# A change to a kernel

A Trainium2 kernel in raw Bass. Each change is traced through the code before it is run; then its result is given, and at the end why.

## The inputs

From the reference program:

~~~python
D_MODEL = 1024
BATCH = 1
SEQ = 512
DEPTH = 1
DEC_BATCH = 1
DEC_SEQ = 1024
PAST_LEN = 128
HEAD_DIM = 64
N_Q_A = 8
N_KV_A = 2
GROUP_A = N_Q_A // N_KV_A
N_HEADS_B = 8
WIDTH_A = N_Q_A * HEAD_DIM
WIDTH_B = N_HEADS_B * HEAD_DIM
MIX_WIDTH = WIDTH_A + WIDTH_B
KV_WIDTH_A = N_KV_A * HEAD_DIM
IN_PROJ_WIDTH = WIDTH_A + 2 * KV_WIDTH_A + 3 * WIDTH_B
Q_BLOCK = 128
GRID_W = 64
ROPE_AXIS_DIM = HEAD_DIM // 2
ROPE_THETA = 10000.0
NA_KH = 8
NA_KW = 16
D_FF = 2816
CONV_W = 3
PLE_DIM = 256
EPS = 1e-6
kernel_name = "hymba_gqa_natten_convffn_ple_encoder"
_drawn_inputs = setup_inputs
def setup_inputs(seed: int = 0) -> dict:
    key = jax.random.key(seed)
    ks = jax.random.split(key, 24)
    f32 = jnp.float32
    def nrm(k, shape, scale):
        return jax.random.normal(k, shape, f32) * scale
    def gain(k, shape):
        return 1.0 + 0.05 * jax.random.normal(k, shape, f32)
    return {
        "x_prompt": nrm(ks[0], (BATCH, SEQ, D_MODEL), 1.0),
        "x_sample": nrm(ks[1], (DEC_BATCH, DEC_SEQ, D_MODEL), 1.0),
        "p_prompt": nrm(ks[2], (DEPTH, BATCH, SEQ, PLE_DIM), 1.0),
        "p_sample": nrm(ks[3], (DEPTH, DEC_BATCH, DEC_SEQ, PLE_DIM), 1.0),
        "attn_norm": gain(ks[4], (DEPTH, D_MODEL)),
        "w_in": nrm(ks[5], (DEPTH, D_MODEL, IN_PROJ_WIDTH), D_MODEL ** -0.5),
        "q_norm_a": gain(ks[6], (DEPTH, HEAD_DIM)),
        "k_norm_a": gain(ks[7], (DEPTH, HEAD_DIM)),
        "rpb_b": nrm(ks[8], (DEPTH, N_HEADS_B, 2 * NA_KH - 1, 2 * NA_KW - 1), 0.1),
        "out_norm_a": gain(ks[9], (DEPTH, WIDTH_A)),
        "out_norm_b": gain(ks[10], (DEPTH, WIDTH_B)),
        "w_out": nrm(ks[11], (DEPTH, MIX_WIDTH, D_MODEL), MIX_WIDTH ** -0.5),
        "ffn_norm": gain(ks[12], (DEPTH, D_MODEL)),
        "w_up": nrm(ks[13], (DEPTH, D_MODEL, 2 * D_FF), D_MODEL ** -0.5),
        "conv_w": nrm(ks[14], (DEPTH, CONV_W, 2 * D_FF), CONV_W ** -0.5),
        "conv_b": nrm(ks[15], (DEPTH, 2 * D_FF), 0.02),
        "w_down": nrm(ks[16], (DEPTH, D_FF, D_MODEL), D_FF ** -0.5),
        "ple_norm": gain(ks[17], (DEPTH, D_MODEL)),
        "w_ple_gate": nrm(ks[18], (DEPTH, D_MODEL, D_MODEL), D_MODEL ** -0.5),
        "w_ple": nrm(ks[19], (DEPTH, PLE_DIM, D_MODEL), PLE_DIM ** -0.5),
        "final_norm": gain(ks[20], (D_MODEL,)),
    }
def setup_inputs(seed=0):
    import zlib
    import numpy as np
    out = dict(_drawn_inputs(seed))
    spreads = {}
    factors = {'conv_b': 4.965, 'ple_norm': 21.724}
    for name, (base, spread) in spreads.items():
        noise = np.random.default_rng([zlib.crc32(name.encode()), seed]).standard_normal(out[name].shape)
        drawn = base * np.exp(spread * noise) if base else spread * noise
        out[name] = __import__('jax').numpy.asarray(drawn.astype(out[name].dtype))
    for name, factor in factors.items():
        out[name] = (out[name] * factor).astype(out[name].dtype)
    return out
~~~

## The kernel

This version passes the check below. Parts that the changes do not touch are left out, as marked.

~~~python
from contextlib import ExitStack
import numpy as np
import concourse.bass as bass
from concourse import mybir
F32 = mybir.dt.float32
F32R = mybir.dt.float32r
ALU = mybir.AluOpType
ACT = mybir.ActivationFunctionType
AXX = mybir.AxisListType.X
P = 128
D = 1024
KT = D // P
TP, TS = 512, 1024
T = TP + TS
GT = 512
G = T // GT
# ... lines 17 to 19 left out
FF = 2816
NJ = FF // P
PLE = 256
EPS = 1e-6
GRID = 64
# ... lines 25 to 29 left out
N_OUT = 8
N_FF = 3 * NJ
N_PLE = 12
OUT0 = N_IN
FF0 = OUT0 + N_OUT
PLE0 = FF0 + N_FF
# ... lines 36 to 42 left out
NA_ROWS, NA_COLS, VROWS = 8, 16, 4
# ... lines 44 to 62 left out
def build(nc, a):
    ctx = ExitStack()
    with ctx:
# ... lines 66 to 68 left out
        KB = 1024
# ... lines 70 to 98 left out
        NH = c("NH", [KT, T], F32R)
        NL = c("NL", [KT, T], F32R)
# ... lines 101 to 104 left out
        H = c("H", [KT, T])
# ... lines 106 to 162 left out
        rstd_h = c("rstd_h", [T])
# ... lines 164 to 169 left out
        ca = c("ca", [T])
        cg = c("cg", [T])
# ... lines 172 to 176 left out
        acc_g = nc.alloc_sbuf_tensor_at("acc_g", [P, 2, GT], F32, offset=X0 + 6 * KB)
# ... lines 178 to 182 left out
        PH, PL = [PH0, PH1], [PL0, PL1]
        ps = ctx.enter_context(nc.psum_tensor("ps", [P, 8, GT], F32))
# ... lines 185 to 189 left out
        def cols(g, n=GT):
            return slice(g * n, (g + 1) * n)
# ... lines 192 to 196 left out
        w_done = sem("w_done")
# ... lines 198 to 216 left out
        def split_hi(act, n, slot, scaled):
            if scaled is None:
                act.wait_ge(w_ld[slot], landed(n, slot))
            else:
                act.wait_ge(w_sc, scaled)
            at_least(act, w_done, n - 1)
            nc.scalar.activation(WH[:, slot, :], raw[:, slot, :], ACT.Copy).then_inc(w_hi, 1)
        def split_lo(dve, n, slot):
            dve.wait_ge(w_hi, n + 1)
            nc.vector.tensor_tensor(WL[:, slot, :], raw[:, slot, :], WH[:, slot, :].bitcast(F32),
                                    ALU.subtract).then_inc(w_lo, 1)
# ... lines 228 to 231 left out
        def project(out, slot, g, ks=range(KT), first=True, last=True):
            for k in ks:
                mm = three_pass(out, WH[:, slot, cols(k, P)], WL[:, slot, cols(k, P)],
                                NH[:, k, cols(g)], NL[:, k, cols(g)], first and k == ks[0], last and k == ks[-1])
            return mm
        st_mm, st_std, st_r, st_bc, st_ok = (sem(f"st_{x}") for x in ("mm", "std", "r", "bc", "ok"))
# ... lines 238 to 244 left out
        def rms_std(act, call, n, bank):
            act.wait_ge(st_mm, call)
            nc.scalar.activation(tok_std[:, 0:n], ps[:, bank, 0:n], ACT.Sqrt, bias=eps[:, 0:1]).then_inc(st_std, 1)
        def rms_recip(dve, call, n):
            dve.wait_ge(st_std, call)
            nc.vector.reciprocal(tok_r[:, 0:n], tok_std[:, 0:n]).then_inc(st_r, 1)
        def rms_spread(pe, call, b, number, bank, free=None):
            pe.wait_ge(st_r, call)
            if free is not None:
                pe.wait_ge(st_ok, free)
# ... lines 255 to 258 left out
        def rms_row(act, number, bank, dst):
            act.wait_ge(st_bc, number)
            nc.scalar.activation(dst, ps[:, bank, :], ACT.Copy).then_inc(st_ok, 1)
# ... lines 262 to 284 left out
        def group_ready(eng, n, g):
            if g == 2:
                eng.wait_ge(w_done, n + 1)
# ... lines 288 to 291 left out
        def signal_group(mm, g):
            mm.then_inc(p_rdy if g < 2 else w_done, 1)
# ... lines 294 to 374 left out
        def s1_tensor(pe):
# ... lines 376 to 395 left out
            def first_body():
# ... lines 397 to 415 left out
                mm.then_inc(w_done, 1)
# ... lines 417 to 421 left out
                mm.then_inc(w_done, 1)
                sums(2)
                spread(2)
                pe.wait_ge(st_ok, G)
# ... lines 426 to 445 left out
        def s1_scalar(act):
# ... lines 447 to 452 left out
            nc.scalar.activation(warm[:], warm[:], ACT.Copy).then_inc(begun, 1)
# ... lines 454 to 457 left out
            def x_split(g):
                for k in range(KT):
                    act.wait_ge(x_ld[k], 16 * (g + 1))
                    nc.scalar.activation(NH[:, k, cols(g)], xst[:, k, :], ACT.Copy).then_inc(x_hi, 1)
# ... lines 462 to 497 left out
            def body(i):
# ... lines 499 to 516 left out
                if i == 3:
                    act.wait_ge(mk_ld, 16)
                    nc.scalar.activation(mask_r[:], mask_in[:], ACT.Copy).then_inc(mk_hi, 1)
# ... lines 520 to 533 left out
            nc.scalar.activation(blk_r[:], blk[:], ACT.Copy).then_inc(blk_ok, 1)
# ... lines 535 to 538 left out
        def s1_vector(dve):
            def x_low(g):
                for k in range(KT):
                    dve.wait_ge(x_hi, KT * g + k + 1)
                    nc.vector.tensor_tensor(NL[:, k, cols(g)], xst[:, k, :], NH[:, k, cols(g)].bitcast(F32),
                                            ALU.subtract).then_inc(x_lo, 1)
                    if g == 0:
                        for n in range(2):
                            first_part_ready(dve, k_hi, w_hi, n, k)
                            part = cols(k, P)
                            nc.vector.scalar_tensor_tensor(WL[:, n, part], raw[:, n, part], gains[:, 0, k:k + 1],
                                                           WH[:, n, part].bitcast(F32), ALU.mult,
                                                           ALU.subtract).then_inc(w_lo if k == KT - 1 else k_lo, 1)
# ... lines 552 to 555 left out
            def square_low(i, g):
                dve.wait_ge(q_sq, (i * 3 + g) * 2 + 2)
                nc.vector.tensor_tensor(qsl[:, g % 2, :], qsq[:, g % 2, :], qsh[:, g % 2, :].bitcast(F32), ALU.subtract).then_inc(q_low, 1)
# ... lines 559 to 565 left out
            def rotary(i, g):
# ... lines 567 to 577 left out
                nc.vector.tensor_tensor(oq[:, cols(g)], qt[:, 0, :], qt[:, 1, :], ALU.add).then_inc(q_fin, 1)
            def low_head(i, g):
                dve.wait_ge(h_hi, 3 * i + g + 1)
                nc.vector.scalar_tensor_tensor(oql[:, cols(g)], oq[:, cols(g)], -QSCALE if i < NA_TILES - 1 else 1.0,
                                               oqh[:, cols(g)].bitcast(F32), ALU.mult, ALU.subtract).then_inc(h_lo, 1)
            def low_plain(i, slot, g):
# ... lines 584 to 587 left out
                if PART[i, slot] == "q":
                    nc.vector.scalar_tensor_tensor(low, whole, -QSCALE, high.bitcast(F32), ALU.mult, ALU.subtract).then_inc(HALF_LO[slot], 1)
                else:
                    nc.vector.tensor_tensor(low, whole, high.bitcast(F32), ALU.subtract).then_inc(HALF_LO[slot], 1)
            def out_plain(i, g, slot):
# ... lines 593 to 595 left out
                bank = ps[:, 3 * slot + g, :]
                dst = (ob if slot else oa)[:, cols(g)]
                r = rstd[:, cols(g)]
                if PART[i, slot] == "q":
                    dst = dst.rearrange("p (t r c) -> p r t c", r=NA_ROWS, c=NA_COLS)
                    bank, r = (x.rearrange("p (r t c) -> p r t c", r=NA_ROWS, c=NA_COLS) for x in (bank, r))
                elif ROW[i, slot] > NA_TILES:
                    dst = dst.rearrange("p (b c r) -> p b r c", c=GRID, r=VROWS)
                    bank, r = (x.rearrange("p (b r c) -> p b r c", r=VROWS, c=GRID) for x in (bank, r))
                nc.vector.tensor_tensor(dst, bank, r, ALU.mult).then_inc(HALF_EV[slot], 1)
# ... lines 606 to 646 left out
            dve.wait_ge(st_ok, 1)
# ... lines 648 to 651 left out
            dve.wait_ge(st_ok, 2)
            out_a(0, 1)
            out_plain(0, 1, 1)
            dve.wait_ge(st_ok, 3)
# ... lines 656 to 742 left out
        def new_values(kind, p, m, after, values_b, mine=range(VBLOCKS)):
# ... lines 744 to 807 left out
        def s2_pool(pool):
# ... lines 809 to 825 left out
            def add(half, p, g):
# ... lines 827 to 829 left out
                nc.gpsimd.tensor_tensor(v, v, sqo[:], ALU.add).then_inc(o_acc, 1)
# ... lines 831 to 982 left out
        def s2_scalar(act):
            def values(p, s):
                act.wait_ge(t_rdy[0], fills("A", p, ("V", s)))
                nc.scalar.activation(VA[s][:, 0:6, :], value_src(0), ACT.Copy).then_inc(t_free[0], 1)
            def values_b(p, block):
                act.wait_ge(v_rdy, value_fills(p, block) + 1)
                dst, src = value_part(block)
                nc.scalar.activation(dst, src, ACT.Copy).then_inc(v_free, 1)
# ... lines 991 to 996 left out
            def turned(kind, p, m, b):
                _, w = window(kind, m)
                act.wait_ge(t_rdy[b], fills(kind, p, ("T", m)))
                if kind == "B":
                    nc.scalar.activation(turned_dst_b(m, w), turned_src(b, len(key_blocks(w))), ACT.Copy).then_inc(t_free[b], 1)
                else:
                    src = turned_src(b, len(split_blocks(w)[b]))
                    nc.scalar.activation(turned_dst(PA, m, w, b), src, ACT.Copy).then_inc(t_free[b], 1)
            def spread_copy(p, b):
                act.wait_ge(r_rdy, p * 6 + b + 1)
                nc.scalar.activation(rspread[:], ps[:, RBANK, 0:2 * P], ACT.Copy).then_inc(o_copy, 1)
            def out_copy(p, b):
# ... lines 1009 to 1011 left out
                nc.scalar.activation(osum[cols(s, DH), :], ps[DH:P, PVBANK, :], ACT.Copy).then_inc(o_copy, 1)
# ... lines 1013 to 1053 left out
        def s2_vector(dve):
# ... lines 1055 to 1087 left out
            def out(kind, p, b):
# ... lines 1089 to 1101 left out
                nc.vector.tensor_tensor(osum[rows, :], ps[0:DH, PVBANK, :], osum[rows, :], ALU.add).then_inc(o_sum, 1)
# ... lines 1103 to 1140 left out
        e_cen, e_tap, e_gl, e_mul, e_hi, e_lo, e_rdy, e_add, f_sq, f_acc, f_hi, f_lo = (
            sem(x) for x in ("e_cen", "e_tap", "e_gl", "e_mul", "e_hi", "e_lo", "e_rdy", "e_add", "f_sq", "f_acc", "f_hi", "f_lo"))
        p_ld, p_hi, p_lo = sem("p_ld"), sem("p_hi"), sem("p_lo")
        acc_zero3, pl_rdy, gt_rdy, g_t, g_sig, g_mul, g_up, g_sq, g_acc, y_dve, y_pool, y_act, warmed = (
            sem(x) for x in ("acc_zero3", "pl_rdy", "gt_rdy", "g_t", "g_sig", "g_mul", "g_up", "g_sq", "g_acc", "y_dve", "y_pool", "y_act", "warmed"))
        CALL4, ROW4 = G + 2, G + 6
        CALL5, ROW5 = CALL4 + G, ROW4 + G
        CALL6, ROW6 = CALL5 + G, ROW5 + G
        def group_sums(pe, call, acc, g, bank):
            if g:
                pe.wait_ge(st_std, call + g - 1)
            for j in range(4):
                mm = nc.tensor.matmul(ps[:, bank, 4 * g + j:4 * g + j + 1], acc[:, cols(j, P)], ones_d[:, 0:1], start=True, stop=True)
            mm.then_inc(st_mm, 1)
        def group_std(act, call, g, bank):
            act.wait_ge(st_mm, call + g)
            nc.scalar.activation(tok_std[:, 4 * g:4 * g + 4], ps[:, bank, 4 * g:4 * g + 4], ACT.Sqrt, bias=eps[:, 0:1]).then_inc(st_std, 1)
        def group_recip(dve, call, g):
            dve.wait_ge(st_std, call + g)
            nc.vector.reciprocal(tok_r[:, 4 * g:4 * g + 4], tok_std[:, 4 * g:4 * g + 4]).then_inc(st_r, 1)
        def s3_sync(sp):
            for k in range(KT):
                sp.wait_ge(oh_lo, (G - 1) * KT + k + 1)
                nc.sync.dma_start(H[:, k, :], a["xT"][cols(k, P), :]).then_inc(x_ld[k], 16)
# ... lines 1165 to 1167 left out
        def s3_pool(pool):
            pool.sem_inc(h_acc, 1)
            pool.wait_ge(pv_done, NPAIR * 6)
            nc.gpsimd.memset(rstd_h[:], 0.0).then_inc(acc_zero, 1)
            pool.wait_ge(acc_zero, 1)
            def body(i, last=False):
                for second in range(2):
                    if not last:
                        scale_weight(pool, i * 2 + (OUT0 + 2 + second), second, 1, None)
                    for g in range(G):
# ... lines 1178 to 1180 left out
                        nc.gpsimd.tensor_tensor(rstd_h[:, cols(g)], rstd_h[:, cols(g)], sqh[:, (3 * second + g) % 2, :],
                                                ALU.add).then_inc(h_acc, 1)
# ... lines 1183 to 1188 left out
        LAST_M = KT - 1
        LAST_C = LAST_M * G
        def last_out_ready(eng, g):
            if g < 2:
                eng.wait_ge(o_rdy, 2 * LAST_M + g + 1)
            else:
                eng.wait_ge(w_done, OUT0 + N_OUT)
        def s3_tensor(pe):
            def spread(n):
                rms_spread(pe, G + 1, ROWS_IN_TURN[n], G + n + 1, 7 - n % 2, G + n - 1 if n > 1 else None)
            def first_tile_out():
                pe.wait_ge(w_lo, OUT0 + 1)
                for g in range(G):
# ... lines 1202 to 1207 left out
                    mm.then_inc(o_rdy if g < 2 else w_done, 1)
# ... lines 1209 to 1214 left out
            def body(i, first=False):
                for second in range(2):
# ... lines 1217 to 1221 left out
                    for g in range(G):
# ... lines 1223 to 1226 left out
                        mm.then_inc(o_rdy if g < 2 else w_done, 1)
# ... lines 1228 to 1230 left out
        def s3_scalar(act):
            act.wait_ge(pv_done, NPAIR * 6)
            for g in range(G):
                act.wait_ge(o_done, NPAIR * 6 - (G - 1 - g) + O_FREE)
                for k in range(KT):
                    nc.scalar.activation(NH[:, k, cols(g)], H[:, k, cols(g)], ACT.Copy).then_inc(oh_hi, 1)
                if g == 0:
                    act.wait_ge(o_done, NPAIR * 6 + O_FREE)
                    act.wait_ge(o_acc, NPAIR * G - 1 + ACC_FREE_O)
                    nc.scalar.activation(sqo[:], H[:, NPAIR - 1, cols(G - 1)], ACT.Square).then_inc(o_sq, 1)
# ... lines 1241 to 1243 left out
            def squares(i, second):
                for g in range(G):
# ... lines 1246 to 1248 left out
                    src = H[:, bass.ds(i * 2 + second, 1), cols(g)].rearrange("p a n -> p (a n)")
                    nc.scalar.activation(sqh[:, (3 * second + g) % 2, :], src, ACT.Square).then_inc(h_sq, 1)
            def body(i):
                for second in range(2):
                    n = i * 2 + (OUT0 + second)
                    if not isinstance(i, int) or second:
                        split_hi(act, n + 1, 1 - second, n + 2)
# ... lines 1256 to 1260 left out
            split_hi(act, OUT0 + LAST_M, 1, OUT0 + LAST_M + 1)
            squares(i, 0)
            split_hi(act, FF0, 0, FF0 + 1)
            for g in range(G):
                last_out_ready(act, g)
                if g == 2:
                    split_hi(act, FF0 + 1, 1, FF0 + 2)
                for k in range(KT):
                    if k == LAST_M:
                        act.wait_ge(h_up, LAST_C + g + 1)
                        act.wait_ge(h_acc, LAST_C + g)
                        nc.scalar.activation(sqh[:, (3 + g) % 2, :], H[:, k, cols(g)], ACT.Square).then_inc(h_sq, 1)
                    nc.scalar.activation(NH[:, k, cols(g)], H[:, k, cols(g)], ACT.Copy).then_inc(n_hi, 1)
        def s3_vector(dve):
            for g in range(G):
                for k in range(KT):
                    dve.wait_ge(oh_hi, KT * g + k + 1)
                    nc.vector.tensor_tensor(NL[:, k, cols(g)], H[:, k, cols(g)], NH[:, k, cols(g)].bitcast(F32),
                                            ALU.subtract).then_inc(oh_lo, 1)
            rms_recip(dve, G + 1, 24)
            def merge(i, second, g):
                c = i * 6 + (3 * second + g)
                if isinstance(i, int) and i == 0 and second == 0:
                    dve.wait_ge(st_ok, G + 2 * (g + 1))
# ... lines 1285 to 1288 left out
                nc.vector.tensor_tensor(to[:, g % 2, 0, :], to[:, g % 2, 0, :], to[:, g % 2, 1, :],
                                        ALU.add).then_inc(r_t, 1)
# ... lines 1291 to 1293 left out
                h = H[:, bass.ds(i * 2 + second, 1), cols(g)].rearrange("p a n -> p (a n)")
                nc.vector.tensor_tensor(h, h, to[:, g % 2, 0, :], ALU.add).then_inc(h_up, 1)
            def body(i, seconds=(0, 1)):
                for second in seconds:
                    n = i * 2 + (OUT0 + second)
                    if not isinstance(i, int) or i or second:
                        split_lo(dve, n + 1, 1 - second)
                    for g in range(G):
                        if g < 2:
                            dve.wait_ge(o_rdy, i * 4 + (2 * second + g + 1))
                        else:
                            dve.wait_ge(w_done, n + 1)
# ... lines 1306 to 1313 left out
            split_lo(dve, FF0, 0)
            for g in range(G):
                last_out_ready(dve, g)
                merge(i, 1, g)
                for k in range(KT):
                    if (g, k) == (1, 4):
                        split_lo(dve, FF0 + 1, 1)
                    dve.wait_ge(n_hi, KT * g + k + 1)
                    nc.vector.tensor_tensor(NL[:, k, cols(g)], H[:, k, cols(g)], NH[:, k, cols(g)].bitcast(F32),
                                            ALU.subtract).then_inc(n_lo, 1)
        H_FREE = KT * G + 2
        DOWN_BANKS = [(6, 7, 1, 2, 0)[c % 5] for c in range(KT * G)]
        LAST_IN = [max(c for c in range(KT * G) if DOWN_BANKS[c] == bank) for bank in range(3)]
        NTILE = KT * G
        LAST_J = NJ - 1
# ... lines 1329 to 1334 stand in the diff
            with eng.Fori(0, (NJ - 2) // 2) as q:
                body(q * 2 + 1, 0)
                body(q * 2 + 2, 1)
        def s4_sync(sp):
            with sp.Fori(0, (N_FF - 2) // 2) as i:
                load_weight(sp, i * 2 + (FF0 + 2), 0)
                load_weight(sp, i * 2 + (FF0 + 3), 1)
            load_weight(sp, PLE0, 0)
            load_weight(sp, PLE0 + 1, 1)
            sp.wait_ge(u_done, 2 * NJ + 1)
            nc.sync.dma_start(rstd_h[:], a["pT"][0:P, :]).then_inc(p_ld, 16)
            sp.wait_ge(p_lo, 1)
            nc.sync.dma_start(rstd_h[:], a["pT"][P:2 * P, :]).then_inc(p_ld, 16)
        def s4_pool(pool):
            pool.sem_inc(h_add, H_FREE)
# ... lines 1350 to 1356 left out
            scale_weight(pool, PLE0 + 1, 1, 3, None)
            for g in range(G):
                for m in range(1, KT):
                    pool.wait_ge(f_sq, KT * g + m + 1)
                    if m == 1:
                        if g == 2:
                            pool.wait_ge(st_mm, CALL5)
                        ins = nc.gpsimd.tensor_tensor(acc_g[:, g % 2, :], sqe[0][:], sqe[1][:], ALU.add)
                    else:
                        pool.wait_ge(f_acc, (KT - 1) * g + m - 1)
                        ins = nc.gpsimd.tensor_tensor(acc_g[:, g % 2, :], acc_g[:, g % 2, :], sqe[m % 2][:], ALU.add)
                    ins.then_inc(f_acc, 1)
        def s4_tensor(pe):
            def norm_sums(g):
                pe.wait_ge(h_acc, LAST_C + g + 2)
                group_sums(pe, CALL4, rstd_h[:, cols(g)], g, 6)
            def norm_row(g):
                rms_spread(pe, CALL4 + g, g, ROW4 + g + 1, 7, ROW4 + g if g else None)
            for g in range(G):
                pe.wait_ge(n_lo, KT * (g + 1))
                for second in range(2):
                    bank = 3 * second + g
                    if g == 0:
                        pe.wait_ge(w_lo, FF0 + second + 1)
                    pe.wait_ge(r_free, 2 * LAST_C + bank + 1)
                    mm = project(ps[:, bank, :], second, g)
                    if g == G - 1:
                        mm.then_inc(w_done, 1)
# ... lines 1385 to 1392 left out
            def up(n, slot, bank, freed, added=None):
                pe.wait_ge(w_lo, n + 1)
                pe.wait_ge(u_done, freed)
                for g in range(G):
                    if added is not None:
                        pe.wait_ge(h_add, added * NTILE + (LAST_IN[g] + 1 + H_FREE))
                    mm = project(ps[:, bank + g, :], slot, g)
                mm.then_inc(w_done, 1)
            def down(n, slot, j):
                pe.wait_ge(w_lo, n + 1)
                pe.wait_ge(m_lo, j + 1)
                for c in range(NTILE):
                    m, g = divmod(c, G)
                    bank = DOWN_BANKS[c]
                    before = [x for x in range(c) if DOWN_BANKS[x] == bank]
                    if before or bank >= 6:
# ... lines 1409 to 1411 left out
                    mm = three_pass(ps[:, bank, :], WH[:, slot, cols(m, P)], WL[:, slot, cols(m, P)], MH[:, cols(g)],
                                    ML[:, cols(g)], True, True)
                    mm.then_inc(d_rdy if c < NTILE - 1 else w_done, 1)
            pe.wait_ge(st_ok, ROW4 + G)
# ... lines 1416 to 1424 left out
            pe.wait_ge(w_lo, WD_A + 1)
            pe.wait_ge(m_lo, LAST_J)
            pe.wait_ge(h_add, (LAST_J - 1) * NTILE + H_FREE)
            for g in range(G):
                for m in (range(KT) if g < 2 else [*range(1, KT), 0]):
                    bank = END_BANKS[m]
                    if g:
                        pe.wait_ge(e_add, KT * (g - 1) + m + 1)
                    elif bank < 6:
                        pe.wait_ge(u_done, 2 * LAST_J + (1 if bank < 3 else 2 if bank == 3 else 3))
                    if (g, m) == (2, 0):
                        pe.wait_ge(st_std, CALL5)
                    mm = three_pass(ps[:, bank, :], WH[:, 0, cols(m, P)], WL[:, 0, cols(m, P)], MH[:, cols(g)], ML[:, cols(g)],
                                    True, False)
                if g == G - 1:
                    mm.then_inc(w_done, 1)
                if g == 0:
                    pe.wait_ge(w_lo, WD_B + 1)
                pe.wait_ge(e_lo, 1 if g == 0 else 2)
                for m in range(KT):
                    mm = three_pass(ps[:, END_BANKS[m], :], WH[:, 1, cols(m, P)], WL[:, 1, cols(m, P)],
                                    NH[:, LAST_M, cols(g)], NL[:, LAST_M, cols(g)], False, True)
                    mm.then_inc(w_done if (g, m) == (G - 1, KT - 1) else e_rdy, 1)
                    if (g, m) == (1, 4):
                        pe.wait_ge(e_add, KT + 1)
                        pe.wait_ge(f_acc, KT - 1)
                        group_sums(pe, CALL5, acc_g[:, 0, :], 0, END_BANKS[0])
        def end_ready(eng, g, m):
            if (g, m) == (G - 1, KT - 1):
                eng.wait_ge(w_done, WD_B + 1)
            else:
                eng.wait_ge(e_rdy, KT * g + m + 1)
        def s4_scalar(act):
            for g in range(G):
                group_std(act, CALL4, g, 6)
            for g in range(G):
                rms_row(act, ROW4 + g + 1, 7, rstd_h[:, cols(g)])
            def centre(j, gate):
                act.wait_ge(u_done, j * 2 + 1 + gate)
                f = j + NJ * gate
                if gate:
# ... lines 1466 to 1468 left out
                nc.scalar.activation((cg if gate else ca)[:], u[:], ACT.Identity, bias=convb[:, bass.ds(f, 1)],
                                     scale=convw[:, bass.ds(f, 1), 1:2].rearrange("p a b -> p (a b)")).then_inc(c_ok, 1)
            def gate_out(j):
                centre(j, 1)
                act.wait_ge(tap, j * 8 + 8)
                nc.scalar.activation(cg[:], cg[:], ACT.Gelu_apprx_tanh).then_inc(gl_ok, 1)
                act.wait_ge(mul_ok, j + 2)
                act.wait_ge(w_done, first_tile(j + 1))
                nc.scalar.activation(MH[:], ca[:], ACT.Copy).then_inc(m_hi, 1)
            split_hi(act, FF0 + 2, 0, FF0 + 3)
            act.wait_ge(h_acc, NTILE + 1)
            centre(0, 0)
            def body(j, odd, last=False):
                n = first_tile(j)
                scaled = FF0 + 1 + j * 2
                split_hi(act, n + 1, 1 - odd, scaled + 1)
                gate_out(j - 1)
                split_hi(act, n + 2, odd, None)
                centre(j, 0)
                split_hi(act, n + 3, 1 - odd, None if last else scaled + 2)
            in_pairs(act, body)
            body(LAST_J, 0, True)
            f = LAST_J + NJ
            act.wait_ge(mul_ok, LAST_J + 1)
            for x, chunk in enumerate(CHUNKS):
# ... lines 1494 to 1521 stand in the diff
            def taps(j, gate, n):
                dve.wait_ge(w_done, n + 1)
                at_least(dve, tap, j * 8 + 4 * gate)
                nc.vector.tensor_tensor(u[:], flat(ps[:, 3 * gate:3 * gate + 3, :]), rstd_h[:], ALU.mult).then_inc(u_done, 1)
                dve.wait_ge(c_ok, j * 2 + 1 + gate)
                f = j + NJ * gate
                buf = cg if gate else ca
                t0 = j * 8 + 4 * gate
                for x, (w, to_, from_) in enumerate((
                        (0, slice(1, TP), slice(0, TP - 1)), (0, slice(TP + 1, T), slice(TP, T - 1)),
                        (2, slice(0, TP - 1), slice(1, TP)), (2, slice(TP, T - 1), slice(TP + 1, T)))):
                    if x > 1:
                        dve.wait_ge(tap, t0 + x - 1)
                    nc.vector.scalar_tensor_tensor(buf[:, to_], u[:, from_], convw[:, bass.ds(f, 1), w:w + 1].rearrange("p a b -> p (a b)"),
                                                   buf[:, to_], ALU.mult, ALU.add).then_inc(tap, 1)
            def gate_out(j, n):
                taps(j, 1, n)
                dve.wait_ge(gl_ok, j + 1)
                nc.vector.tensor_tensor(ca[:], ca[:], cg[:], ALU.mult).then_inc(mul_ok, 1)
                dve.wait_ge(m_hi, j + 1)
                nc.vector.tensor_tensor(ML[:], ca[:], MH[:].bitcast(F32), ALU.subtract).then_inc(m_lo, 1)
            def add_down(j, n, split_next):
                for c in range(NTILE):
# ... lines 1545 to 1547 left out
                    else:
                        dve.wait_ge(w_done, n + 1)
                    h = H[:, m, cols(g)]
                    nc.vector.tensor_tensor(h, h, ps[:, DOWN_BANKS[c], :], ALU.add).then_inc(h_add, 1)
                    if c == 3:
                        split_lo(dve, *split_next)
            dve.wait_ge(st_ok, ROW4 + G)
            dve.wait_ge(h_up, NTILE)
            split_lo(dve, FF0 + 2, 0)
            taps(0, 0, FF0)
            def front(j, odd):
                n = first_tile(j)
                split_lo(dve, n + 1, 1 - odd)
                if isinstance(j, int) and j == 1:
                    gate_out(0, FF0 + 1)
                else:
                    gate_out(j - 1, n - 2 if not isinstance(j, int) or j > 1 else FF0 + 1)
                split_lo(dve, n + 2, odd)
# ... lines 1566 to 1571 left out
            f = LAST_J + NJ
            dve.wait_ge(w_done, WD_A)
            dve.wait_ge(tap, LAST_J * 8 + 4)
            for x, chunk in enumerate(CHUNKS):
                nc.vector.tensor_tensor(u[:, chunk], flat(ps[:, 3:6, :])[:, chunk], rstd_h[:, chunk], ALU.mult).then_inc(u_done, 1)
            def end_tap(x, w):
                lo, hi = CHUNKS[x].start, CHUNKS[x].stop
                to_, from_ = (slice(lo + 1, hi), slice(lo, hi - 1)) if w == 0 else (slice(lo, hi - 1), slice(lo + 1, hi))
                if w == 0:
                    dve.wait_ge(e_cen, x + 1)
                else:
                    dve.wait_ge(e_tap, 2 * x + 1)
                nc.vector.scalar_tensor_tensor(cg[:, to_], u[:, from_], convw[:, f, w:w + 1], cg[:, to_], ALU.mult,
                                               ALU.add).then_inc(e_tap, 1)
            def end_mul(x):
                dve.wait_ge(e_gl, x + 1)
                nc.vector.tensor_tensor(ca[:, CHUNKS[x]], ca[:, CHUNKS[x]], cg[:, CHUNKS[x]], ALU.mult).then_inc(e_mul, 1)
            def end_low(x):
                dve.wait_ge(e_hi, x + 1)
                nc.vector.tensor_tensor(NL[:, LAST_M, CHUNKS[x]], ca[:, CHUNKS[x]], NH[:, LAST_M, CHUNKS[x]].bitcast(F32),
# ... lines 1592 to 1604 stand in the diff
            def rest(g, m):
# ... lines 1606 to 1626 stand in the diff
        SUM_BANK, ROW_BANKS = 0, (3, 1, 4)
        Y_DVE = (KT, 6, 6)
        def gate_ready(eng, q, x):
            s, g = UNITS[q][x]
            if g == G - 1:
                eng.wait_ge(w_done, PLE0 + 3 * q + 2 + s)
            else:
                eng.wait_ge(gt_rdy, 4 * q + sum(y[1] < G - 1 for y in UNITS[q][:x + 1]))
        def plane(q, x):
            s, g = UNITS[q][x]
            return 3 * s + g
        def s5_sync(sp):
            for n in range(PLE0 + 2, NW):
                load_weight(sp, n, n % 2)
            for g in range(G):
                for m in range(KT):
# ... lines 1643 to 1646 left out
                    nc.sync.dma_start(a["yT"][cols(m, P), cols(g)], H[:, m, cols(g)]).then_inc(stored, 16)
            sp.wait_ge(stored, 16 * KT * G)
        def s5_pool(pool):
            pool.wait_ge(st_mm, CALL5 + 2)
            nc.gpsimd.memset(acc_h[:], 0.0).then_inc(acc_zero3, 1)
            for n in range(PLE0 + 2, NW):
                if (n - PLE0) % 3:
                    scale_weight(pool, n, n % 2, 3, None)
            for g in range(1, G):
                pool.wait_ge(st_ok, ROW6 + g + 1)
                pool.wait_ge(y_act, KT * (g + 1) - sum(Y_DVE[:g + 1]))
                for m in range(Y_DVE[g], KT):
                    h = H[:, m, cols(g)]
                    nc.gpsimd.tensor_tensor(h, h, rstd_h[:, cols(g)], ALU.mult).then_inc(y_pool, 1)
        def s5_tensor(pe):
            def ple(q, c, ks):
                s, g = divmod(c, G)
                slot = (PLE0 + 3 * q) % 2
                for k in ks:
                    w = cols(2 * s + k, P)
                    mm = three_pass(ps[:, c, :], WH[:, slot, w], WL[:, slot, w], PH[k][:, cols(g)], PL[k][:, cols(g)], k == 0, k == 1)
                if k:
                    mm.then_inc(pl_rdy if c < 5 else w_done, 1)
            def gate(q, x, bank):
# ... lines 1671 to 1699 stand in the diff
                    for c in range(6):
# ... lines 1701 to 1706 stand in the diff
                        pe.wait_ge(g_acc, 6 * q + x)
                        group_sums(pe, CALL6, acc_h[:, cols(x // 2 - 1)], x // 2 - 1, SUM_BANK)
                    if q == NQ - 1 and x in (3, 5):
                        g = (x - 3) // 2
                        rms_spread(pe, CALL6 + g, g, ROW6 + g + 1, ROW_BANKS[g])
            pe.wait_ge(g_acc, 6 * NQ)
            group_sums(pe, CALL6, acc_h[:, cols(2)], 2, SUM_BANK)
            rms_spread(pe, CALL6 + 2, 2, ROW6 + 3, ROW_BANKS[2])
        def s5_scalar(act):
            def row5(g):
                act.wait_ge(p_lo, 2)
                rms_row(act, ROW5 + g + 1, 5, rstd_h[:, cols(g)])
            def unit(q, x):
                u_ = 6 * q + x
                s, g = UNITS[q][x]
                act.wait_ge(g_t, u_ + 1)
                nc.scalar.activation(gate_t[:], gate_t[:], ACT.Sigmoid).then_inc(g_sig, 1)
                if u_ == 6 * NQ - 2:
                    group_std(act, CALL6, 1, SUM_BANK)
                if u_ == 6 * NQ - 1:
                    rms_row(act, ROW6 + 2, ROW_BANKS[1], rstd_h[:, cols(1)])
                act.wait_ge(g_up, u_ + 1)
                nc.scalar.activation(ps[:, 7 - x % 2, :], H[:, 2 * q + s, cols(g)], ACT.Square).then_inc(g_sq, 1)
                if u_ == 6 * NQ - 2:
                    nc.scalar.activation(warm[:], eps[:], ACT.Sigmoid).then_inc(warmed, 1)
# ... lines 1732 to 1750 stand in the diff
                        group_std(act, CALL6, 0, SUM_BANK)
                    if q == NQ - 1 and x == 3:
                        rms_row(act, ROW6 + 1, ROW_BANKS[0], rstd_h[:, cols(0)])
                    if q == NQ - 1 and x in (3, 5):
                        g = x // 2
                        for m in range(Y_DVE[g], KT):
                            nc.scalar.activation(H[:, m, cols(g)], H[:, m, cols(g)], ACT.Identity,
                                                 scale=final_g[:, m:m + 1]).then_inc(y_act, 1)
            act.wait_ge(warmed, 2)
            group_std(act, CALL6, 2, SUM_BANK)
            rms_row(act, ROW6 + 3, ROW_BANKS[2], rstd_h[:, cols(2)])
        def s5_vector(dve):
            def scaled(g, ms):
                for m in ms:
                    nc.vector.scalar_tensor_tensor(H[:, m, cols(g)], H[:, m, cols(g)], final_g[:, m:m + 1], rstd_h[:, cols(g)],
                                                   ALU.mult, ALU.mult).then_inc(y_dve, 1)
            def unit(q, x, early=None, late=None):
                u_ = 6 * q + x
                s, g = UNITS[q][x]
# ... lines 1770 to 1780 stand in the diff
                        dve.wait_ge(w_done, PLE0 + 3 * q + 1)
                    else:
                        dve.wait_ge(pl_rdy, 5)
                nc.vector.tensor_tensor(gate_t[:], gate_t[:], ps[:, c, :], ALU.mult).then_inc(g_mul, 1)
                dve.wait_ge(g_mul, u_ + 1)
                h = H[:, 2 * q + s, cols(g)]
# ... lines 1787 to 1799 stand in the diff
                    split_lo(dve, n + 1, (n + 1) % 2)
                if q == NQ - 1:
                    split_lo(dve, n + 2, n % 2)
                for x in range(6):
                    if q == 0 and x < G:
                        dve.wait_ge(st_ok, ROW5 + x + 1)
                    if q == NQ - 1 and x == 4:
                        dve.wait_ge(st_ok, ROW6 + 1)
                    if q == NQ - 1 and x == 4:
                        scaled(0, range(2))
                        unit(q, x, (0, [2]), (0, [3]))
                    elif q == NQ - 1 and x == 5:
                        scaled(0, range(4, 7))
# ... lines 1813 to 1818 stand in the diff
                        split_lo(dve, n + 3, (n + 1) % 2)
                    if q == NQ - 1 and x in (2, 4):
                        group_recip(dve, CALL6, x // 2 - 1)
            dve.wait_ge(st_ok, ROW6 + 2)
            scaled(1, range(2))
            group_recip(dve, CALL6, 2)
            scaled(1, range(2, Y_DVE[1]))
            dve.wait_ge(st_ok, ROW6 + 3)
            scaled(2, range(Y_DVE[2]))
        block = ctx.enter_context(nc.Block())
        @block.sync
        def _(sp):
            s1_sync(sp)
            end_stage(sp, 0)
            s2_sync(sp)
            s3_sync(sp)
# ... lines 1835 to 1957 left out
~~~

## The check

Each version is built for the chip and then run in the instruction-level simulator with its race detector on. The run must end, and the outputs must be finite and agree with the reference within bounds. A version can fail by a data race, a semaphore race, a deadlock, NaN or inf, wrong values, a read of memory that it has not written, or a refusal by the build. The simulator fills memory that was never written with NaN and refuses most reads of bytes that still belong to an earlier tile. The race detector takes semaphore waits and drains, with what follows from them, as order. Queue order serves between TensorE's matmuls and transposes, except in the row-tile case below; on another engine it does not order a compute instruction's write after an earlier compute instruction's read, whatever the distance. It also counts as data races, when nothing orders them, two engines on one PSUM bank and 32-partition quadrant, reads included; two matmuls from different row tiles of one tiling mode into one bank and quadrant; and two Pool instructions in which different Q7 cores both read or both write the same 16 partitions, the cores being counted from each operand's start partition. A wait on an engine's compute instruction covers its earlier compute instructions. Most reads of SBUF or PSUM bytes last written under another tensor's name are refused, padding included.

## Change 1, to the kernel above

~~~diff
--- before.py
+++ after.py
@@ -1329,6 +1329,7 @@
         WD_A, WD_B = PLE0 - 2, PLE0 - 1
         END_BANKS = [6, 7, 0, 1, 2, 3, 4, 5]
         CHUNKS = [slice(0, TP), slice(TP, T)]
+        SUM_BANK5 = 6
         def first_tile(j):
             return j * 3 + (FF0 - 1)
         def in_pairs(eng, body):
@@ -1494,28 +1495,40 @@
                 act.wait_ge(u_done, 2 * LAST_J + 2 + x)
                 nc.scalar.activation(cg[:, chunk], u[:, chunk], ACT.Identity, bias=convb[:, f:f + 1],
                                      scale=convw[:, f, 1:2]).then_inc(e_cen, 1)
-            for x, chunk in enumerate(CHUNKS):
-                act.wait_ge(e_tap, 2 * x + 2)
-                nc.scalar.activation(cg[:, chunk], cg[:, chunk], ACT.Gelu_apprx_tanh).then_inc(e_gl, 1)
+            def end_gelu(x):
+                act.wait_ge(e_tap, 2 + x * 2)
+                nc.scalar.activation(cg[:, CHUNKS[x]], cg[:, CHUNKS[x]], ACT.Gelu_apprx_tanh).then_inc(e_gl, 1)
+            def end_high(x):
                 act.wait_ge(e_mul, x + 1)
-                nc.scalar.activation(NH[:, LAST_M, chunk], ca[:, chunk], ACT.Copy).then_inc(e_hi, 1)
-            act.wait_ge(p_ld, 16)
-            act.wait_ge(e_lo, 2)
-            nc.scalar.activation(PH[0][:], rstd_h[:], ACT.Copy).then_inc(p_hi, 1)
+                nc.scalar.activation(NH[:, LAST_M, CHUNKS[x]], ca[:, CHUNKS[x]], ACT.Copy).then_inc(e_hi, 1)
+            end_gelu(0)
+            end_high(0)
+            end_gelu(1)
             for g in range(G):
                 for m in range(KT):
+                    if (g, m) == (0, 2):
+                        end_high(1)
+                    if (g, m) == (0, 5):
+                        act.wait_ge(p_ld, 16)
+                        act.wait_ge(e_lo, 2)
+                        nc.scalar.activation(PH[0][:], rstd_h[:], ACT.Copy).then_inc(p_hi, 1)
+                    if (g, m) == (1, 3):
+                        group_std(act, CALL5, 0, END_BANKS[0])
+                    if (g, m) == (1, 6):
+                        split_hi(act, PLE0, 0, None)
+                    if (g, m) == (1, 7):
+                        act.wait_ge(p_ld, 32)
+                        act.wait_ge(w_done, WD_A + 1)
+                        nc.scalar.activation(PH[1][:], rstd_h[:], ACT.Copy).then_inc(p_hi, 1)
+                    if (g, m) == (2, 2):
+                        split_hi(act, PLE0 + 1, 1, FF0 + 2 * NJ + 1)
+                    if (g, m) == (2, 5):
+                        group_std(act, CALL5, 1, SUM_BANK5)
                     act.wait_ge(e_add, KT * g + m + 1)
                     nc.scalar.activation(NH[:, m, cols(g)], H[:, m, cols(g)], ACT.Copy).then_inc(f_hi, 1)
                     used = (KT - 1) * g + (max(m - 2, 1) if m > 1 else m - 1)
                     at_least(act, f_acc, used)
                     nc.scalar.activation(sqe[m % 2][:], H[:, m, cols(g)], ACT.Square).then_inc(f_sq, 1)
-                    if (g, m) == (1, KT - 1):
-                        group_std(act, CALL5, 0, END_BANKS[0])
-                        split_hi(act, PLE0, 0, None)
-                    if g == 2 and m == 5:
-                        act.wait_ge(p_ld, 32)
-                        act.wait_ge(w_done, WD_A + 1)
-                        nc.scalar.activation(PH[1][:], rstd_h[:], ACT.Copy).then_inc(p_hi, 1)
         def s4_vector(dve):
             for g in range(G):
                 group_recip(dve, CALL4, g)
@@ -1592,13 +1605,11 @@
                                         ALU.subtract).then_inc(e_lo, 1)
             end_tap(0, 0)
             end_tap(0, 2)
-            split_lo(dve, WD_B, 1)
             end_tap(1, 0)
             end_mul(0)
+            split_lo(dve, WD_B, 1)
+            end_low(0)
             end_tap(1, 2)
-            end_low(0)
-            end_mul(1)
-            end_low(1)
             def p_low(k):
                 dve.wait_ge(p_hi, k + 1)
                 nc.vector.tensor_tensor(PL[k][:], rstd_h[:], PH[k][:].bitcast(F32), ALU.subtract).then_inc(p_lo, 1)
@@ -1606,21 +1617,36 @@
                 dve.wait_ge(f_hi, KT * g + m + 1)
                 nc.vector.tensor_tensor(NL[:, m, cols(g)], H[:, m, cols(g)], NH[:, m, cols(g)].bitcast(F32),
                                         ALU.subtract).then_inc(f_lo, 1)
-            for g in range(G):
-                for m in range(KT):
-                    end_ready(dve, g, m)
-                    h = H[:, m, cols(g)]
-                    nc.vector.tensor_tensor(h, h, ps[:, END_BANKS[m], :], ALU.add).then_inc(e_add, 1)
-                    if m:
-                        rest(g, m - 1)
-                    elif g:
-                        rest(g - 1, LAST_M)
-                    if g == 0 and m == 3:
-                        p_low(0)
-                    if (g, m) == (2, 1):
-                        split_lo(dve, PLE0, 0)
-            rest(G - 1, LAST_M)
-            p_low(1)
+            def added(g, m):
+                end_ready(dve, g, m)
+                h = H[:, m, cols(g)]
+                nc.vector.tensor_tensor(h, h, ps[:, END_BANKS[m], :], ALU.add).then_inc(e_add, 1)
+            for m in range(KT):
+                added(0, m)
+                if m == 1:
+                    end_mul(1)
+                if m == 4:
+                    end_low(1)
+            p_low(0)
+            rest(0, 0)
+            for m in range(KT):
+                added(1, m)
+                if m % 2:
+                    rest(0, 1 + m // 2)
+            group_recip(dve, CALL5, 0)
+            for m in range(KT):
+                added(2, m)
+                if m == 2:
+                    split_lo(dve, PLE0, 0)
+                if m == 5:
+                    p_low(1)
+            split_lo(dve, PLE0 + 1, 1)
+            for m in range(5, KT):
+                rest(0, m)
+            for m in range(KT):
+                rest(1, m)
+                if m == 3:
+                    group_recip(dve, CALL5, 1)
         NQ = KT // 2
         SCALED4 = FF0 + 2 * NJ
         UNITS = [[(s, g) for s in range(2) for g in range(G)]] * (NQ - 1) + [[(s, g) for g in range(G) for s in range(2)]]
@@ -1671,29 +1697,30 @@
                 s, g = UNITS[q][x]
                 n = PLE0 + 3 * q + 1 + s
                 pe.wait_ge(w_lo, n + 1)
-                project(ps[:, bank, :], n % 2, g).then_inc(gt_rdy if g < G - 1 else w_done, 1)
+                for k in range(KT):
+                    if q == 0 and s == 0:
+                        pe.wait_ge(f_lo, KT * g + k + 1)
+                    mm = project(ps[:, bank, :], n % 2, g, [k], k == 0, k == KT - 1)
+                mm.then_inc(gt_rdy if g < G - 1 else w_done, 1)
             pe.wait_ge(w_lo, PLE0 + 1)
             for c in range(5):
                 pe.wait_ge(e_add, KT * (G - 1) + c + 3)
                 ple(0, c, (0,))
             pe.wait_ge(e_add, KT * (G - 1) + 1)
             pe.wait_ge(f_acc, (KT - 1) * 2)
-            group_sums(pe, CALL5, acc_g[:, 1, :], 1, 6)
+            group_sums(pe, CALL5, acc_g[:, 1, :], 1, SUM_BANK5)
             pe.wait_ge(p_lo, 2)
             for c in range(5):
                 ple(0, c, (1,))
             pe.wait_ge(e_add, KT * G)
             rms_spread(pe, CALL5, 0, ROW5 + 1, 5)
-            pe.wait_ge(f_lo, KT)
             gate(0, 0, 7)
             pe.wait_ge(f_acc, (KT - 1) * 3)
-            group_sums(pe, CALL5, acc_g[:, 0, :], 2, 6)
+            group_sums(pe, CALL5, acc_g[:, 0, :], 2, SUM_BANK5)
             rms_spread(pe, CALL5 + 1, 1, ROW5 + 2, 5, ROW5 + 1)
+            pe.wait_ge(st_std, CALL5 + 2)
+            gate(0, 1, 6)
             rms_spread(pe, CALL5 + 2, 2, ROW5 + 3, 5, ROW5 + 2)
-            pe.wait_ge(st_ok, ROW5 + 3)
-            ple(0, 5, (0, 1))
-            pe.wait_ge(f_lo, KT * G)
-            gate(0, 1, 6)
             for q in range(NQ):
                 if q:
                     pe.wait_ge(w_lo, PLE0 + 3 * q + 1)
@@ -1701,6 +1728,9 @@
                         pe.wait_ge(g_mul, 6 * (q - 1) + UNITS[q - 1].index(divmod(c, G)) + 1)
                         ple(q, c, (0, 1))
                 for x in range(2 if q == 0 else 0, 6):
+                    if q == 0 and x == 2:
+                        pe.wait_ge(st_ok, ROW5 + 3)
+                        ple(0, 5, (0, 1))
                     pe.wait_ge(g_acc, 6 * q + x - 1)
                     gate(q, x, 7 - x % 2)
                     if q == NQ - 1 and x in (2, 4):
@@ -1732,19 +1762,20 @@
                 if u_ == 6 * NQ - 1:
                     act.wait_ge(warmed, 1)
                     nc.scalar.activation(warm[:], eps[:], ACT.Sqrt).then_inc(warmed, 1)
-            split_hi(act, PLE0 + 1, 1, SCALED4 + 1)
-            group_std(act, CALL5, 1, 6)
             row5(0)
-            group_std(act, CALL5, 2, 6)
+            group_std(act, CALL5, 2, SUM_BANK5)
             row5(1)
             row5(2)
             for q in range(NQ):
                 n = PLE0 + 3 * q
                 if q:
                     split_hi(act, n + 1, (n + 1) % 2, SCALED4 + 2 * q + 1)
-                split_hi(act, n + 2, n % 2, SCALED4 + 2 * q + 2)
+                if q:
+                    split_hi(act, n + 2, n % 2, SCALED4 + 2 * q + 2)
                 for x in range(6):
                     unit(q, x)
+                    if q == 0 and x == 0:
+                        split_hi(act, n + 2, n % 2, SCALED4 + 2)
                     if x == 2 and q < NQ - 1:
                         split_hi(act, n + 3, (n + 1) % 2, None)
                     if q == NQ - 1 and x == 2:
@@ -1770,11 +1801,17 @@
                 c = plane(q, x)
                 bank = ps[:, 7 - x % 2, :]
                 gate_ready(dve, q, x)
-                if x:
+                if u_:
                     dve.wait_ge(g_up, u_)
+                else:
+                    dve.wait_ge(f_acc, (KT - 1) * G)
                 nc.vector.tensor_tensor(gate_t[:], bank, rstd_h[:, cols(g)], ALU.mult).then_inc(g_t, 1)
                 if early:
                     scaled(*early)
+                if u_ == 0:
+                    group_recip(dve, CALL5, 2)
+                    for m in range(3):
+                        rest(m)
                 dve.wait_ge(g_sig, u_ + 1)
                 if x == 0 or q == 0 and c == 5 or q == NQ - 1:
                     if c == 5 or q:
@@ -1787,13 +1824,15 @@
                 nc.vector.tensor_tensor(h, h, gate_t[:], ALU.add).then_inc(g_up, 1)
                 if late:
                     scaled(*late)
+                if u_ == 0:
+                    rest(3)
+                    dve.wait_ge(acc_zero3, 1)
                 dve.wait_ge(g_sq, u_ + 1)
                 nc.vector.tensor_tensor(acc_h[:, cols(g)], acc_h[:, cols(g)], bank, ALU.add).then_inc(g_acc, 1)
-            group_recip(dve, CALL5, 0)
-            split_lo(dve, PLE0 + 1, 1)
-            group_recip(dve, CALL5, 1)
-            group_recip(dve, CALL5, 2)
-            dve.wait_ge(acc_zero3, 1)
+            def rest(m):
+                dve.wait_ge(f_hi, KT * (G - 1) + m + 1)
+                nc.vector.tensor_tensor(NL[:, m, cols(G - 1)], H[:, m, cols(G - 1)], NH[:, m, cols(G - 1)].bitcast(F32),
+                                        ALU.subtract).then_inc(f_lo, 1)
             for q in range(NQ):
                 n = PLE0 + 3 * q
                 if q:
@@ -1813,6 +1852,9 @@
                         unit(q, x, (0, [7]))
                     else:
                         unit(q, x)
+                    if x == 0 and q == 0:
+                        for m in range(4, KT):
+                            rest(m)
                     if x == 0 and q < NQ - 1:
                         split_lo(dve, n + 2, n % 2)
                     if x == 2 and q < NQ - 1:
~~~

### Trace

1. Hunks in order.
- Adds `SUM_BANK5 = 6`.
- ScalarE tail: `end_gelu(0)`, `end_high(0)` and `end_gelu(1)` come before the (g, m) loop; `end_high(1)`, both `PH` copies, `group_std` and two `split_hi` calls are spread through it. Touches `e_gl`, `e_hi`, `p_hi`, `st_std`, `w_hi`, `sqe`, `cg`, NH.
- VectorE chunk tail: `split_lo(WD_B)` and `end_low(0)` move, `end_tap(1, 2)` goes last.
- VectorE add loop: `added`, `rest`, `p_low`, `group_recip` regrouped. Touches `e_add`, `f_lo`, `p_lo`, `st_r`, `w_lo`.
- TensorE stage 5: per-k `f_lo` waits, bank 6 sums, `gate(0, 1, 6)` before the third spread, `ple(0, 5)` moved to x == 2.
- ScalarE stage 5: `PLE0 + 1` split leaves, `PLE0 + 2` split goes after unit 0.
- VectorE stage 5: `f_acc` wait for unit 0, third `group_recip`, eight `rest(m)` for columns 2, and `acc_zero3` inside unit 0.

2. Chunk tail. VectorE makes `e_tap` 1, 2, 3 and then waits `e_gl >= 1`. ScalarE gives that after `e_tap >= 2`. `end_mul(0)` makes `e_mul` 1, `end_high(0)` makes `e_hi` 1, and `end_low(0)` makes `e_lo` 1. `end_tap(1, 2)` waits `e_tap >= 3`, which its predecessor `end_tap(1, 0)` has met, and makes 4. `end_gelu(1)` waits for 4. `split_lo(WD_B, 1)` needs `w_hi >= WD_B + 1`. With `first_tile(21) = FF0 + 62`, the last body splits up to n+3 = FF0+65 = WD_B, before the centre chunks. No cycle.

3. Can TensorE's g = 0 second half start with half of the product? It waits `e_lo >= 1` and reads `NH[:, LAST_M, cols(0)]`, which is chunk 0 (0:512). For g = 1 it waits for 2, and chunk 1 is 512:1536. The writes of chunk 1 touch other bytes.

4. Group 0 by hand. VectorE: added m=0 and 1, then `end_mul(1)` on `e_gl >= 2`, which ScalarE issued before its loop. ScalarE: (0,0), (0,1), then `end_high(1)` on `e_mul >= 2`, placed before the `f_acc >= 1` wait of (0,2). VectorE at m=4 waits `e_hi >= 2` and makes `e_lo` 2. ScalarE at (0,5) waits `e_lo >= 2` and `p_ld >= 16`; SP needs `u_done >= 45`, and the two last chunks give 44 and 45. `p_low(0)` follows added(0,7). This closes.

5. Squares now run before `e_lo` reaches 2: `sqe[0]`, `sqe[1]` and Pool's `acc_g` are written at (0,0) and (0,1), while `ca`, `cg` chunk 1 are still live. Do they share bytes? `acc_g` sits at `X0 + 6 * KB`; `ca` and `cg` come from `c(...)`; the lines placing `sqe`, `u` and X0 are left out. `u` is dead by then in any case, since `end_gelu(1)` waits `e_tap >= 4`. No printed line shows an overlap with `ca` or `cg`; this stays as a residue of doubt.

6. Group 1. ScalarE at (1,3) waits `st_mm >= CALL5`. TensorE gives it after (1,4), on `e_add >= 9` and `f_acc >= 7`. Group 0's eight squares are done, and `added(1, 0)` needs only `e_rdy >= 9`. Bank 6: VectorE's read of (1,0) ended with `e_add` 9, and (2,0) waits `st_std` CALL5, so the sums are neither collided with nor overwritten.

7. ScalarE at (1,6): `split_hi(PLE0, 0, None)` asks `w_done >= PLE0 - 1`, which is the end of TensorE's g = 2 first half. That needs `e_add` up to 16 while ScalarE has only passed (1,5). Cycle? VectorE between added(1,0) and added(1,7) runs only `rest(0, 1..3)`, needing `f_hi` up to 4, already there. So `e_add` reaches 16, `st_std` CALL5 was given at (1,3), and TensorE proceeds. Its `WD_A + 1` is also what PH[1] waits for at (1,7). The second p load waits `p_lo >= 1`, and that follows the first PH copy, so `rstd_h` is not overwritten under a reader.

8. Group 2. VectorE at m=2 needs `w_hi >= PLE0 + 1`, from (1,6). At m=5 it needs `p_hi` 2, from (1,7). ScalarE at (2,2) needs `w_done >= PLE0`, the end of TensorE's whole second half, which waits on nothing further. At (2,5) it needs `st_mm >= CALL5 + 1`: TensorE first wants `w_lo >= PLE0 + 1`, then `e_add` 19 to 23, then `f_acc >= 14`. VectorE reaches 23 without ScalarE's (2,5), and the g=1 squares are complete. It closes. TensorE's PH[0], PL[0] reads are covered because `p_low(0)` is an earlier VectorE instruction than the awaited `w_lo`.

9. `f_lo` indexing. VectorE order: rest(0,0), rest(0,1..4), rest(0,5..7), rest(1,0..7), then stage 5 rest 0..2, 3, 4..7. Increment number KT*g+k+1 is therefore exactly (g, k), as the per-k wait requires: 1, 13 for (1,4), 24 for the last. Only s == 0 waits; s == 1 units follow on TensorE's queue.

10. Stage 5 head. TensorE: spread 0 needs `st_r` CALL5, given after group 1. `gate(0, 0, 7)` needs `w_lo >= PLE0 + 2`, from the split after group 2. Third sums need `f_acc >= 21` and `st_std` CALL5+1. Spread 1 needs `st_r` CALL5+1 (inside rest(1,*)) and `st_ok` ROW5+1. Then `pe.wait_ge(st_std, CALL5 + 2)` protects bank 6 before `gate(0, 1, 6)`. ScalarE gives it after `row5(0)`. `gate(0, 1, 6)` needs `f_lo` 16, complete before unit 0.

11. Spread 2 needs `st_r` CALL5+2, from VectorE inside unit 0 after `g_t` and before its `g_sig` wait. ScalarE's sigmoid waits behind `row5(2)`, which needs spread 2. Order: gate(0,0), VectorE `g_t`, recip, spread 2, `row5(2)`, sigmoid. No cycle. Placing that recip after the `g_sig` wait would have locked; it is before.

12. After unit 0 ScalarE's `split_hi(PLE0 + 2)` waits `w_done >= PLE0 + 1`. At x == 2 TensorE waits `st_ok` ROW5+3 and issues `ple(0, 5)`, which is that increment, before its `g_acc` wait. `gate(0, 2)` then makes PLE0+2, as `gate_ready` expects. It waits `f_lo` 24: VectorE gives `rest(4..7)` before waiting on the new `w_hi`.

13. H hazards. Unit 0 writes `H[:, 0, cols(0)]`: `gt_rdy` follows `f_lo` 8, and `f_acc >= 21` follows all ScalarE squares. For columns 2 the write at x == 2 follows `w_done` PLE0+2, which follows `f_lo` 24. Columns 1 follow `f_lo` 16.

14. `gate_t` is first written with only `f_acc >= 21`, earlier than TensorE's sum of `acc_g[:, 0]` is known to finish. That is sound if `gate_t` shares bytes with `sqe` or nothing; its placement is left out. `acc_h` is cleared after `st_mm >= CALL5 + 2`, and `acc_zero3` is waited for before the add. For later units `g_up >= u_` orders `gate_t` reuse.

15. Banks at unit 0: ScalarE's square writes bank 7 after `g_up` 1, VectorE reads it after `g_sq` 1, and `gate(0, 2)` rewrites it after `g_acc` 1. TensorE works in 6 and 5 meanwhile. The Trainium skill's PSUM page forbids two engines in one bank and quadrant at once; these waits keep them apart.

16. Every count and cross-engine wait closes. The riskiest new access is `gate(0, 1, 6)` over the sums in bank 6, closed by `pe.wait_ge(st_std, CALL5 + 2)`. The remaining risk is a data race if the placement, in part unprinted, puts `sqe`, `acc_g` or `gate_t` on live bytes. A pass is the forecast.

Verdict before the run: it passes the check (chance of passing: 77 in 100).

### Result

The version passed the check. It also gave the right result on a Trainium2 chip.

## Why change 1 passed

A near version deadlocked:

~~~text
DeadlockException: Deadlock detected!
simulate(): machine quiescent with 19 timeline(s) still parked — deadlock:
  core 0 I-10683: parked on SemWait { wait: SyncWait { sync_type: semaphore, id: 231, ant_name: Some("g_sig"), wait_mode: sem_ge_imm, wait_value: Some(1), wait_reg: None }, receive_overhead_ns: 11 }
  core 0 I-1101: parked on SemWait { wait: SyncWait { sync_type: semaphore, id: 101, ant_name: Some("w_ld0"), wait_mode: sem_ge_imm, wait_value: Some(784), wait_reg: None }, receive_overhead_ns: 35 }
[cut]
~~~

From that version to this one:

~~~diff
--- before.py
+++ after.py
@@ -1729,9 +1729,9 @@
                         ple(q, c, (0, 1))
                 for x in range(2 if q == 0 else 0, 6):
-                    pe.wait_ge(g_acc, 6 * q + x - 1)
-                    gate(q, x, 7 - x % 2)
                     if q == 0 and x == 2:
                         pe.wait_ge(st_ok, ROW5 + 3)
                         ple(0, 5, (0, 1))
+                    pe.wait_ge(g_acc, 6 * q + x - 1)
+                    gate(q, x, 7 - x % 2)
                     if q == NQ - 1 and x in (2, 4):
                         pe.wait_ge(g_acc, 6 * q + x)
@@ -1771,7 +1771,10 @@
                 if q:
                     split_hi(act, n + 1, (n + 1) % 2, SCALED4 + 2 * q + 1)
-                split_hi(act, n + 2, n % 2, SCALED4 + 2 * q + 2)
+                if q:
+                    split_hi(act, n + 2, n % 2, SCALED4 + 2 * q + 2)
                 for x in range(6):
                     unit(q, x)
+                    if q == 0 and x == 0:
+                        split_hi(act, n + 2, n % 2, SCALED4 + 2)
                     if x == 2 and q < NQ - 1:
                         split_hi(act, n + 3, (n + 1) % 2, None)
~~~

The place most easily broken is the first trip of the sigmoid-gate stage, where `split_hi` for PLE0 + 2 asks `w_done` for PLE0 + 1. That count comes from `ple(0, 5, (0, 1))` in this version. TensorE issues it at x == 2 after `pe.wait_ge(st_ok, ROW5 + 3)` and before `pe.wait_ge(g_acc, 6 * q + x - 1)`, so it needs no finished unit. ScalarE reaches the split only after `unit(0, 0)`.

In the near version ScalarE met the split before unit 0, while TensorE waited for `g_acc >= 1` before both `gate(0, 2, 7)` and `ple(0, 5, (0, 1))`. `g_acc` 1 needs unit 0's sigmoid and square, which stood behind the split. VectorE therefore parked on `g_sig` 1, as the message prints for I-10683. The `w_ld0` 784 wait is likely a consequence; its lines are left out.

By the code, moving either side breaks that cycle (not run singly). The TensorE order also keeps `w_done` in meaning: with `gate(0, 2, 7)` first, that gate would supply PLE0 + 1 while `ple(0, 5, (0, 1))` still had to read the slot that the split overwrites.

The deciding rule comes from the code: each engine takes its waits in program order, and `w_done` is a bare count.

The trace in hindsight. Step 12 decided it: it puts `ple(0, 5)` "before its `g_acc` wait" and the split after unit 0. Step 11 closes the related `st_r` and `g_sig` cycle. Step 16 ranks bank 6 as riskiest, whereas the near run points to the order in step 12.

Recounted: `u_done` 45, `e_add` 19 to 23, `f_lo` 13 for (1,4), `w_done` PLE0 + 2 for `gate(0, 2)`.

Steps 5 and 14 rested on left-out placements of `sqe`, `u`, X0 and `gate_t`. The simulator pass settles that no race was found there, and the chip run separately gave the right result.

To carry over. When a weight split or a small matmul is moved across a unit loop, follow the count it waits for to its producer, and check that no wait before that producer needs a unit queued behind the split. Check also that the increments of the shared counter keep their order.
